# A change to a kernel

A Trainium2 kernel in raw Bass. Each change is traced through the code before it is run; then its result is given, and at the end why.

## The inputs

From the reference program:

~~~python
D_MODEL = 1024
BATCH = 1
SEQ = 1024
DEPTH = 1
N_META = 16
HGRN_HEAD_V = 128
HGRN_WIDTH = D_MODEL // 2
HGRN_HEADS = HGRN_WIDTH // HGRN_HEAD_V
HGRN_EXPAND = 128
HGRN_KDIM = HGRN_HEADS * HGRN_EXPAND
CHUNK = 64
POOL_WINDOWS = (2, 4, 8, 16)
POOL_GROUPS = len(POOL_WINDOWS)
POOL_WIDTH = D_MODEL // 2
POOL_GROUP_DIM = POOL_WIDTH // POOL_GROUPS
D_FF = 2816
CONV_WIDTH = 3
EPS = 1e-6
LOG_FLOOR = 1e-30
SPLITS = (HGRN_KDIM, HGRN_KDIM, HGRN_WIDTH, HGRN_WIDTH, POOL_WIDTH, D_MODEL, D_MODEL)
IN_COLS = sum(SPLITS)
ATT_HEADS = 8
ATT_KV_HEADS = 2
ATT_HEAD_DIM = 64
ATT_GROUP = ATT_HEADS // ATT_KV_HEADS
WINDOW = 128
BLOCK = 128
ML_HEADS = 4
ML_HEAD_DIM = 128
ML_CHUNK = 64
CONV_WIDTH_2 = 4
MEM_LEN = 256
X_HEADS = 4
X_HEAD_DIM = 128
N_GROUPS = 4
EXPERTS_PER_GROUP = 8
N_EXPERTS = N_GROUPS * EXPERTS_PER_GROUP
TOP_K = 2
D_EXPERT = 512
MOE_BLOCK = 128
ATT_Q = ATT_HEADS * ATT_HEAD_DIM
ATT_KV = ATT_KV_HEADS * ATT_HEAD_DIM
ML_W = ML_HEADS * ML_HEAD_DIM
def setup_inputs(seed=0):
    out = dict(first_inputs(seed))
    for name, value in second_inputs(seed + 1).items():
        if name != "x":
            out[name + "_2"] = value
    return out
def setup_inputs(seed=0):
    import zlib
    import numpy as np
    out = dict(_drawn_inputs(seed))
    spreads = {}
    factors = {'ffn_conv_b': 3.187,
     'conv_b_2': 7.349,
     'att_sinks_2': 3.051,
     'norm_att_out_2': 5.505,
     'norm_ml_out_2': 5.01,
     'norm_cross_2': 8.0,
     'norm_mem_2': 8.0,
     'norm_ffn_2': 4.099,
     'b_router_group_2': 5.819,
     'b_router_expert_2': 6.589,
     'norm_final_2': 2.815}
    for name, (base, spread) in spreads.items():
        noise = np.random.default_rng([zlib.crc32(name.encode()), seed]).standard_normal(out[name].shape)
        drawn = base * np.exp(spread * noise) if base else spread * noise
        out[name] = __import__('jax').numpy.asarray(drawn.astype(out[name].dtype))
    for name, factor in factors.items():
        out[name] = (out[name] * factor).astype(out[name].dtype)
    return out
~~~

## The kernel

This version passes the check below. Parts that the changes do not touch are left out, as marked.

~~~python
from contextlib import ExitStack
import concourse.bass as bass
from concourse import mybir
F32 = mybir.dt.float32
F32R = mybir.dt.float32r
I32 = mybir.dt.int32
U32 = mybir.dt.uint32
ALU = mybir.AluOpType
ACT = mybir.ActivationFunctionType
AX = mybir.AxisListType
ds = bass.ds
P = 128
D = 1024
KD = D // P
SEQ = 1024
META = 16
HEAD = P - META
WIDE = SEQ + P
CHUNKS = WIDE // P
HALF = 4
TAPS = 3
LIVE = SEQ + TAPS - 1
# ... lines 23 to 27 left out
BANK = 512
LINE = 32
STREAM = 34 * LINE
# ... lines 31 to 34 left out
LIVES = ((0, 342), (342, 342), (684, 342))
# ... lines 36 to 42 left out
ML_H = 4
# ... lines 44 to 51 left out
def sems(ctx, nc, stage, names):
    return [nc.alloc_semaphore(name=f"{stage}_{n}") for n in names.split()]
def free(n):
    return n + 1
def ready(n):
    return n + 3
def buffer(ctx, nc, name, shape, dt=F32, side="left"):
    return ctx.enter_context(nc.sbuf_tensor(name, shape, dt, side=side))
# ... lines 60 to 74 left out
VEC = vec_columns()
def product(pe, out, w, x, c, n, made=None):
    (wh, wl), (xh, xl) = w, x
# ... lines 78 to 88 left out
def tiles_of(x):
    return [x[:, t, :] for t in range(x.shape[1])]
class Weights:
    def __init__(self, ctx, nc, name, used, raw, hi, lo):
        self.loaded0, self.loaded1, self.hi_made, self.lo_made = sems(ctx, nc, name, "w_in0 w_in1 w_hi w_lo")
        self.raw, self.hi, self.lo = raw, hi, lo
        self.used = used
    def load(self, sp, n, s, source):
        sp.wait_ge(self.lo_made, free(n))
        sp.dma_start(self.raw[:, s, :, :], source).then_inc((self.loaded0, self.loaded1)[s], 16)
    def high(self, act, n, s, round_):
        loads = 16
        act.wait_ge((self.loaded0, self.loaded1)[s], loads * round_ + loads)
        act.wait_ge(self.used, free(n))
        act.copy(self.hi[:, s, :, :], self.raw[:, s, :, :]).then_inc(self.hi_made, 1)
    def low(self, pool, n, s):
        pool.wait_ge(self.hi_made, n + 1)
        pool.tensor_tensor(self.lo[:, s, :, :], self.raw[:, s, :, :], self.hi[:, s, :, :], ALU.subtract).then_inc(self.lo_made, 1)
# ... lines 107 to 125 left out
def stage_load(nc, ctx, A, K, bank, h0, u, h0_dram, v_d, raw, w_in, early):
    (meta_in, gain_in, rows_in, rows_zero, ident_zero, ident_made, eps_made, made, turned, squared, rstd_made, scaled, x_turned, xn_turned, low_kept,
     high_kept, u_hi, u_lo, stored, first_hi, wv_hi, wv_lo, vmm, v_kept, v_out0, v_out1, zeros_made, zeros_out) = sems(
# ... lines 129 to 133 left out
    ident, ones, vec, level, causal, sums_d = (K[n] for n in ("ident", "ones", "vec", "level", "causal", "reset"))
    lower, eps = K["lower"], K["eps"]
    uh, ul = u
    x = A["x"]
    BLOCKS = NB + 1
    with ExitStack() as inner:
# ... lines 140 to 143 left out
        sq = buffer(inner, nc, "l_sq", [P, D])
# ... lines 145 to 167 left out
        def _(sp):
            def load(b):
                if b in (RING - 1, RING):
                    sp.wait_ge(wv_lo, b)
                sp.dma_start(xs[:, (b - 1) % RING, :], x[0, (b - 1) * P:b * P, :]).then_inc(x_in[b - 1], 16)
            def store(g):
                sp.wait_ge(low_kept, 2 * g + 3)
                sp.wait_ge(high_kept, 2 * g + 3)
                cols = slice(META + 2 * g * P if g else 0, META + (2 * g + 2) * P)
# ... lines 177 to 386 left out
def stage_hgrn_in(nc, ctx, A, K, bank, u, q_d, k_d, lf_d, raw, wh, wl, w_in, early):
    hi_made, lo_made, mm, taken, lb_made, chain, small, fixed, logged, q_out0, q_out1, kf_made, kf_out0, kf_out1 = sems(
# ... lines 389 to 394 left out
    with ExitStack() as inner:
# ... lines 396 to 405 left out
        def _(sp):
            def load(n):
                if n >= 4:
                    sp.wait_ge(lo_made, n - 3)
                c = first_column(n)
                sp.dma_start(raw[:, n % 2, :, :], w[:, :, c * P:(c + 1) * P]).then_inc(w_in[n % 2], 16)
# ... lines 412 to 442 left out
            def high(n):
                act.wait_ge(w_in[n % 2], 16 * (n // 2) + 16)
                if n >= 4:
                    act.wait_ge(mm, n - 1)
                act.copy(wh[:, n % 2, :, :], raw[:, n % 2, :, :]).then_inc(hi_made, 1)
# ... lines 448 to 479 left out
            def low(n):
                dve.wait_ge(hi_made, n - 1)
                dve.tensor_tensor(wl[:, n % 2, :, :], raw[:, n % 2, :, :], wh[:, n % 2, :, :], ALU.subtract).then_inc(lo_made, 1)
# ... lines 483 to 526 left out
def stage_recur(nc, ctx, A, K, bank, u, q_d, k_d, lf_d, v_d, o, sig_d, pool_d, raw, wh, wl, pool_rows, proj):
# ... lines 528 to 530 left out
    (w0, w1, hi_made, lo_made, dmm, kept, sig_out0, sig_out1, pool_chain, pooled, pool_out, pool_in, proj_in) = sems(
        ctx, nc, "g", "w0 w1 hi_made lo_made dmm kept sig_out0 sig_out1 pool_chain pooled pool_out pool_in proj_in")
    lf_in, qk_in, v_in, w_in, sig_out = (lf0, lf1), (qk0, qk1), (v0, v1), (w0, w1), (sig_out0, sig_out1)
# ... lines 534 to 537 left out
    LAST = CHUNKS - 1
# ... lines 539 to 541 left out
    with ExitStack() as inner:
# ... lines 543 to 552 left out
        flat = pool_rows[:, :, :].rearrange("p g t -> p (g t)")
# ... lines 554 to 569 left out
        def _(sp):
            def weights(n):
# ... lines 572 to 574 left out
            def decays(c):
                if c >= 2:
                    sp.wait_ge(summed, c - 1)
                sp.dma_start(lfc[:, c % 2, :], lf_d[c].rearrange("p h t -> p (h t)")).then_inc(lf_in[c % 2], 16)
# ... lines 579 to 673 left out
        def _(dve):
# ... lines 675 to 680 left out
            def low(n):
                dve.wait_ge(hi_made, n + 1)
                dve.tensor_tensor(wl[:, n % 2, :, :], raw[:, n % 2, :, :], wh[:, n % 2, :, :], ALU.subtract).then_inc(lo_made, 1)
# ... lines 684 to 686 left out
            def differences(c, first, end):
# ... lines 688 to 692 left out
                for l in range(first, min(end, LEVELS)):
                    left, right = halves(b[:, :], l)
# ... lines 695 to 779 left out
        def _(act):
# ... lines 781 to 790 left out
            def high(n):
                act.wait_ge(w_in[n % 2], 16 * (n // 2))
                act.copy(wh[:, n % 2, :, :], raw[:, n % 2, :, :]).then_inc(hi_made, 1)
# ... lines 794 to 814 left out
            def turn(c):
                act.wait_ge(turned, c + 1)
                act.copy(kdt[:, :], KV[:, :]).then_inc(kd_kept, 1)
            def output(c):
                act.wait_ge(o_mm, c + 1)
                if c == 0:
                    act.copy(o[:, :, 0:P - FIRST], heads(OUT[:, :])[:, :, FIRST:P]).then_inc(o_kept, 1)
                else:
                    act.copy(o[:, :, P - FIRST + (c - 1) * P:P - FIRST + c * P], heads(OUT[:, :])).then_inc(o_kept, 1)
            act.sem_inc(hi_made, 2)
# ... lines 825 to 827 left out
            for c in range(CHUNKS):
                for l in range(GROUPS):
                    i = GROUPS * c + l
                    if l == GROUPS - 1:
                        keep(i + FIRST_PARTS - 1)
                        turn(c)
                        continue
                    keep(i + FIRST_PARTS - 1)
                    if l == 0 and c:
                        output(c - 1)
# ... lines 838 to 848 stand in the diff
    w_pool = A["w_branch_pool"][0].rearrange("(k p) n -> p k n", p=P)
    oh, ol = tiles_of(op[0]), tiles_of(op[1])
    ph, pl = tiles_of(pz)[0:HALF], tiles_of(pz)[HALF:]
    zl = tiles_of(pz)
    UNITS = 2 * KD
    NP = len(LIVES)
    SUMS = NP * HALF
    with ExitStack() as inner:
        raw = buffer(inner, nc, "b_w", [P, 2, HALF, P])
        wh = buffer(inner, nc, "b_w_hi", [P, 2, HALF, P], F32R)
        wl = buffer(inner, nc, "b_w_lo", [P, 2, HALF, P], F32R)
        gate = buffer(inner, nc, "b_gate", [P, 2, LIVE])
        sq = buffer(inner, nc, "b_sq", [P, 2, 342])
# ... lines 862 to 864 left out
        def _(sp):
            def weights(n):
# ... lines 867 to 870 left out
            def gates(n):
                if n - 2 >= KD:
                    sp.wait_ge(z_made, n - 1 - KD)
                elif n >= 2:
                    sp.wait_ge(b_made, NP * (n - 1))
                sp.dma_start(gate[:, n % 2, :], sig_d[HALF + (KD if n < KD else 0) + n % KD]).then_inc(g_in[n % 2], 16)
            weights(0)
            weights(1)
            sp.dma_start(z[:, HALF:, :], sig_d[0:HALF].rearrange("g p t -> p g t")).then_inc(sig_in, 16)
            gates(0)
            gates(1)
# ... lines 882 to 887 stand in the diff
                n = LIVES[q % NP][1]
                if q >= 2:
                    pe.wait_ge(logs, q - 1)
                pe.wait_ge(sq_made, q + 1)
                pe.matmul(bank[6 + q % 2][:, 0:n], ones[:, :], sq[:, q % 2, 0:n], start=True, stop=True).then_inc(sums, 1)
            def unit(n):
                x = (ph, pl) if n < KD else (oh, ol)
                pe.wait_ge(lo_made, n + 1)
                for j, (c, size) in enumerate(LIVES):
                    e = NP * n + j
                    if e < SUMS:
                        sum_part(e)
                    if 6 <= e < NP * KD + 6:
                        pe.wait_ge(b_made, e - 5)
                    elif e >= 6:
                        pe.wait_ge(a_made, e - 5 - NP * KD)
                    made = p_lo if e == 0 else a_lo if e == NP * KD else None
                    product(pe, bank[NP * (n % 2) + j][:, 0:size], (wh[:, n % 2], wl[:, n % 2]), x, c, size, made).then_inc(mm, 1)
# ... lines 906 to 915 left out
        def _(act):
            act.preload_act_table_set(LN_EXP)
            def high(n):
                act.wait_ge(w_in[n % 2], 16 * (n // 2) + 16)
                if n >= 2:
                    act.wait_ge(mm, NP * (n - 1))
                act.copy(wh[:, n % 2, :, :], raw[:, n % 2, :, :]).then_inc(hi_made, 1)
# ... lines 923 to 948 left out
            for e in range(NP * UNITS):
                n, j = divmod(e, NP)
# ... lines 951 to 954 left out
                if e > NP and e % NP == 1 and e // NP <= HALF:
                    head_high(e // NP - 1)
                if j == NP - 1:
                    if n + 2 < UNITS:
                        high(n + 2)
# ... lines 960 to 967 stand in the diff
                dve.wait_ge(hi_made, n + 1)
                dve.tensor_tensor(wl[:, n % 2, :, :], raw[:, n % 2, :, :], wh[:, n % 2, :, :], ALU.subtract).then_inc(lo_made, 1)
            def norm(q):
                h, (c, n) = q // NP, LIVES[q % NP]
# ... lines 972 to 975 left out
            def gate_head(h):
                dve.wait_ge(normed, NP * h + NP)
# ... lines 978 to 980 left out
                dve.wait_ge(a_hi, h + 1)
                dve.tensor_tensor(ol[h], o[:, h, :], oh[h], ALU.subtract).then_inc(a_lo, 1)
# ... lines 983 to 988 stand in the diff
                for j, (c, n) in enumerate(LIVES):
                    m = dve.scalar_tensor_tensor(pl[g][:, c:c + n], bank[NP * (g % 2) + j][:, 0:n], scale, ph[g][:, c:c + n], ALU.mult, ALU.subtract)
# ... lines 991 to 993 left out
            for e in range(NP * UNITS):
                n, j = divmod(e, NP)
                c, size = LIVES[j]
                if e > NP and e % NP == 2 and e // NP <= HALF:
# ... lines 998 to 1003 stand in the diff
                if n < KD:
                    if n >= HALF and j == 0:
                        dve.wait_ge(gated, n - HALF + 1)
                    dve.tensor_tensor(z[:, n, c:c + size], part, product_part, ALU.mult).then_inc(b_made, 1)
                else:
                    dve.tensor_tensor(part, part, product_part, ALU.mult).then_inc(a_made, 1)
                if e < SUMS:
                    norm(e)
# ... lines 1012 to 1047 stand in the diff
                sp.dma_start(raw[:, e, :, :], ffn_source(A, e)[:, :, 0:P]).then_inc(w_in[e], 16)
            for s in range(2):
                sp.wait_ge(h_in[s], 8 * KD)
        @block.tensor
        def _(pe):
            pe.sem_inc(mm, 2)
            def tile(n, s):
                pe.wait_ge(wt.lo_made, ready(n))
                pe.wait_ge(kept, free(n))
                for j, (c, w_) in enumerate(splits):
                    m = product(pe, bank[ns * s + j][:, 0:w_], wt.pair(s), x, c, w_)
                m.then_inc(mm, 1)
# ... lines 1060 to 1062 left out
            pe.wait_ge(kept, ready(KD - 2))
            pe.wait_ge(added, ready(KD - 2))
            for j, (c, w_) in enumerate(splits):
                pe.matmul(bank[FIRST_SUMS[j]][:, 0:w_], K["ones"][:, :], acc[:, c:c + w_], start=True, stop=False)
            pe.wait_ge(squared, ready(KD - 1))
            for j, (c, w_) in enumerate(splits):
                pe.matmul(bank[FIRST_SUMS[j]][:, 0:w_], K["ones"][:, :], sq[:, 1, c:c + w_], start=False, stop=True)
# ... lines 1070 to 1075 stand in the diff
                    for j, (c, n) in enumerate(splits):
                        m = dve.tensor_copy(y[:, ds(2 * i + s, 1), c:c + n], bank[ns * s + j][:, 0:n])
                    m.then_inc(kept, 1)
        @block.scalar
        def _(act):
            act.sem_inc(squared, 2)
            def square(n, s):
# ... lines 1083 to 1093 stand in the diff
            act.preload_act_table_set(LN_EXP)
        @block.gpsimd
# ... lines 1096 to 1103 stand in the diff
                if n == KD - 1:
                    continue
                pool.wait_ge(squared, ready(n))
                if n == 0:
                    pool.tensor_copy(acc[:, :], sq[:, 0, :]).then_inc(added, 1)
                else:
                    pool.wait_ge(added, ready(n - 1))
                    pool.tensor_tensor(acc[:, :], acc[:, :], sq[:, n % 2, :], ALU.add).then_inc(added, 1)
def stage_ffn(nc, ctx, A, K, bank, y, acc, h, h_store, u, inner_, raw, w_in, wh, wl, down_raw, down_in):
    (hi_g, hi_u, lo_g, lo_u, first_lo, gmm, umm, g_kept, conv1, conv2, conv3, gelu_made, weighed, inner_made, logs, rstd_made, scaled,
     h_made, sq_made, sq_used, u_hi, u_lo, logs2, rstd2, stored, down_hi) = sems(
        ctx, nc, "f", "hi_g hi_u lo_g lo_u first_lo gmm umm g_kept conv1 conv2 conv3 gelu_made weighed inner_made logs rstd_made scaled "
        "h_made sq_made sq_used u_hi u_lo logs2 rstd2 stored down_hi")
    hi_made, lo_made = (hi_g, hi_u), (lo_g, lo_u)
    vec, ones, eps = K["vec"], K["ones"], K["eps"]
# ... lines 1119 to 1121 left out
    after = [vec[:, VEC["ffn_pre"] + k:VEC["ffn_pre"] + k + 1] for k in range(KD)]
    uh, ul = u
    with ExitStack() as inner:
        g = buffer(inner, nc, "f_gate", [P, LIVE])
        sq = inner_[:, :, :].rearrange("p k t -> p (k t)")[:, 0:2 * LIVE].rearrange("p (s t) -> p s t", s=2)
# ... lines 1127 to 1129 left out
        def _(sp):
            def load(n):
                for e in range(2):
                    sp.wait_ge(lo_made[e], n + 1)
                    sp.dma_start(raw[:, e, :, :], sources[e][:, :, ds(n * P, P)]).then_inc(w_in[e], 16)
# ... lines 1135 to 1154 left out
        def _(pe):
            def tile(n, s):
# ... lines 1157 to 1162 left out
                pe.wait_ge(inner_made, free(n))
                for j, (c, w) in enumerate(SEQS):
                    m = product(pe, bank[3 + 2 * s + j][:, 0:w], (wh[:, 1], wl[:, 1]), u, TAPS - 1 + c, w)
                m.then_inc(umm, 1)
            def first(e, splits, at, shift, k, done):
                for j, (c, w) in enumerate(splits):
                    out, cols = bank[at + j][:, 0:w], slice(shift + c, shift + c + w)
                    pe.matmul(out, wh[:, e, k, :], uh[k][:, cols], start=k == 0, stop=False)
                    pe.matmul(out, wh[:, e, k, :], ul[k][:, cols], start=False, stop=False)
                    m = pe.matmul(out, wl[:, e, k, :], uh[k][:, cols], start=False, stop=k == KD - 1)
# ... lines 1173 to 1182 stand in the diff
                    m = pe.matmul(bank[5 + j][:, 0:n], ones[:, :], sq[:, k % 2, c:c + n], start=k == 0, stop=k == KD - 1)
                m.then_inc(sq_used, 1)
                pe.wait_ge(u_lo, k + 1)
                first(0, LIVES, 0, 0, k, gmm)
                first(1, SEQS, 3, TAPS - 1, k, umm)
            pe.wait_ge(logs2, len(LIVES))
# ... lines 1189 to 1193 left out
        def _(act):
            def high(e, n):
                act.wait_ge(w_in[e], 16 * n + 16)
                act.copy(wh[:, e, :, :], raw[:, e, :, :]).then_inc(hi_made[e], 1)
# ... lines 1198 to 1207 left out
            inverse_root(act, [bank[FIRST_SUMS[j]][:, 0:n] for j, (c, n) in enumerate(LIVES)], [rstd[:, c:c + n] for c, n in LIVES],
                         eps[:, 0:1], logs, rstd_made)
            high(0, 0)
# ... lines 1211 to 1219 stand in the diff
            act.preload_act_table(ACT.Gelu_apprx_tanh)
            with act.Fori(0, KF - 1) as n:
                step(n, True)
            act.wait_ge(gmm, KF)
            act.wait_ge(down_in[0], 16)
            act.copy(wh[:, 0, :, :].rearrange("p k n -> p (k n)"), down_raw[:, 0, :]).then_inc(down_hi, 1)
            step(KF - 1, False)
        @block.vector
        def _(dve):
            dve.sem_inc(g_kept, 1)
            dve.sem_inc(inner_made, 2)
            dve.sem_inc(conv3, 1)
# ... lines 1232 to 1234 left out
            def low(k):
                dve.wait_ge(u_hi, k + 1)
                dve.scalar_tensor_tensor(ul[k], h[:, k, :], after[k], uh[k], ALU.mult, ALU.subtract).then_inc(u_lo, 1)
            def tile(n, s):
# ... lines 1239 to 1251 left out
                dve.tensor_tensor(part, part, token[:, TAPS - 1:LIVE], ALU.mult).then_inc(weighed, 1)
# ... lines 1253 to 1261 left out
            dve.wait_ge(rstd_made, len(LIVES))
            scale(0)
            add(0)
# ... lines 1265 to 1274 stand in the diff
            low(KD - 1)
            dve.wait_ge(rstd2, len(LIVES))
            dve.wait_ge(h_made, KD)
            tile(0, 0)
            tile(1, 1)
            dve.wait_ge(stored, 16 * (KD // 2))
# ... lines 1281 to 1286 stand in the diff
    w = A["ffn_w_down"][0]
    PAIRS_K = KF // 2
    with ExitStack() as inner:
        xh = buffer(inner, nc, "d_x_hi", [P, 2, BANK], F32R)
        xl = buffer(inner, nc, "d_x_lo", [P, 2, BANK], F32R)
        sqs = buffer(inner, nc, "d_sq", [P, 4, BANK])
        block = inner.enter_context(nc.Block())
        @block.sync
        def _(sp):
            for half in range(2):
                with sp.Fori(1 - half, PAIRS_K) as i:
                    for s in range(2):
                        sp.wait_ge(lo_made, free(KF * half + 2 * i + s))
                        sp.dma_start(raw[:, s, :], w[ds((2 * i + s) * P, P), :]).then_inc(w_in[s], 16)
                if half == 0:
                    sp.dma_start(h[:, :, :], h_load).then_inc(h_in, 16)
            sp.wait_ge(h_in, 16)
        @block.tensor
        def _(pe):
            pe.sem_inc(used, 2)
            def step(half, k, s, first=False, last=False):
                pe.wait_ge(lo_made, ready(KF * half + k))
                for j in range(KD):
                    if first and half:
                        pe.wait_ge(kept, j + 1)
# ... lines 1312 to 1315 left out
                    if last:
                        m.then_inc(mm, 1)
                if last:
                    pe.wait_ge(mm, KD * (half + 1))
                    pe.sem_inc(used, 1)
                else:
                    m.then_inc(used, 1)
            for half in range(2):
                step(half, 0, 0, first=True)
                step(half, 1, 1)
                with pe.Fori(1, PAIRS_K - 1) as i:
                    for s in range(2):
# ... lines 1328 to 1339 stand in the diff
            def low(half, k, s, made=False):
                dve.wait_ge(hi_made, KF * half + k + 1)
                part = hidden[:, ds(k, 1), half * BANK:(half + 1) * BANK].rearrange("p a t -> p (a t)")
                if not made:
                    dve.tensor_tensor(wl[:, s, :], raw[:, s, :], wh[:, s, :], ALU.subtract)
                dve.tensor_tensor(xl[:, s, :], part, xh[:, s, :], ALU.subtract).then_inc(lo_made, 1)
            def keep(half):
                for j in range(KD):
                    dve.wait_ge(mm, KD * half + j + 1)
                    dve.tensor_copy(y[j][:, half * BANK:(half + 1) * BANK], bank[j][:, :]).then_inc(kept, 1)
# ... lines 1350 to 1362 left out
        def _(act):
            def high(half, k, s, n_in, made=False):
                act.wait_ge(used, free(KF * half + k))
                if not made:
                    act.wait_ge(w_in[s], 16 * n_in)
                    act.copy(wh[:, s, :], raw[:, s, :])
                part = hidden[:, ds(k, 1), half * BANK:(half + 1) * BANK].rearrange("p a t -> p (a t)")
                act.copy(xh[:, s, :], part).then_inc(hi_made, 1)
            def square(half):
                for j in range(KD):
# ... lines 1373 to 1376 left out
                    act.activation(sqs[:, n % 4, :], y[j][:, half * BANK:(half + 1) * BANK], ACT.Square).then_inc(squared, 1)
# ... lines 1378 to 1390 left out
        @block.gpsimd
        def _(pool):
            for half in range(2):
# ... lines 1394 to 1400 stand in the diff
                        pool.tensor_copy(part, sqs[:, n % 4, :]).then_inc(added, 1)
                    else:
                        pool.wait_ge(added, n)
                        pool.tensor_tensor(part, part, sqs[:, n % 4, :], ALU.add).then_inc(added, 1)
# ... lines 1405 to 1409 left out
def stage_in2(nc, ctx, A, K, bank, y, h, h_store, u, qa, ka, va, qk, vm, og, cols, dist, sinks, rows_d):
    (gin0, gin1, w0, w1, misc, g_hi, g_lo, g_used, gmm, sig_made, g_kept, hi_made, lo_made, mm, taken, conv, conv_used, cleared,
     gates_made, rturned, act_rows, rows, aturned, cols_made, rows_out, made, logs, rstd_made, scaled, h_made, sq_made, sq_used, u_hi, u_lo, logs2,
     rstd2, turned2, rcol_made, stored) = sems(
# ... lines 1414 to 1416 left out
    g_in, w_in = (gin0, gin1), (w0, w1)
    ident, vec, reset, ones, eps = K["ident"], K["vec"], K["reset"], K["ones"], K["eps"]
# ... lines 1419 to 1425 left out
    uh, ul = u
    with ExitStack() as inner:
        raw = buffer(inner, nc, "i_raw", [P, KD * WIDTHS2[0]])
        wh = buffer(inner, nc, "i_w_hi", [P, KD * WIDTHS2[0]], F32R)
        wl = buffer(inner, nc, "i_w_lo", [P, KD * WIDTHS2[0]], F32R)
# ... lines 1431 to 1442 left out
        sq = [og[:, 2 * j:2 * j + 2, :].rearrange("p c t -> p (c t)") for j in range(2)]
# ... lines 1444 to 1580 left out
            def high(n):
                act.wait_ge(w_in[n % 2], LOADS[n])
                if n < 2:
                    act.wait_ge(gmm, NB)
                else:
                    act.wait_ge(mm, n - 1)
                act.copy(slot(wh, n), slot(raw, n)).then_inc(hi_made, 1)
# ... lines 1588 to 1643 left out
            def low(n):
                dve.wait_ge(hi_made, n + 1)
                dve.tensor_tensor(slot(wl, n), slot(raw, n), slot(wh, n), ALU.subtract).then_inc(lo_made, 1)
# ... lines 1647 to 1753 left out
def stage_mixers(nc, ctx, A, K, bank, qa, ka, va, qk, vm, og, cols, dist, sinks, rows_d, mk, mv, mem_rows, w_in):
# ... lines 1755 to 1765 left out
    ident, ones, vec, eps, causal = (K[n] for n in ("ident", "ones", "vec", "eps", "causal"))
# ... lines 1767 to 1771 left out
    LAST = NB - 1
    with ExitStack() as inner:
# ... lines 1774 to 1839 left out
        def _(pe):
# ... lines 1841 to 1850 left out
            def decays(c):
                if c:
                    pe.wait_ge(state, c + 1)
                for h in range(ML_H):
                    m = pe.matmul(M[:, head(h)], qk[:, 4 + h, chunk(c)], qk[:, h, chunk(c)], start=True, stop=True)
                m.then_inc(fmm, 1)
# ... lines 1857 to 1896 left out
            def write(c):
                pe.wait_ge(kw_made, c + 1)
                for h in range(ML_H):
                    if h == ML_H - 1:
# ... lines 1901 to 1908 stand in the diff
                        if n:
                            pe.wait_ge(hb_kept, n)
                        else:
                            pe.wait_ge(kw_made, 1)
                    if g >= 2:
                        pe.wait_ge(pt_kept, 4 * n + g - 1)
                    pe.wait_ge(exped, 8 * n + 2 * g + 2)
                    for r in range(4):
                        m = pe.transpose(T[1 - g % 2][:, r * P:(r + 1) * P], lg[:, n % 2, 2 * g + r // 2, (r % 2) * P:(r % 2 + 1) * P], ident[:, :])
                    m.then_inc(turned, 1)
# ... lines 1919 to 1955 left out
            for i in range(NB):
# ... lines 1957 to 1965 left out
                    memory_project(i - 1)
                write(i)
                if i < LAST:
# ... lines 1969 to 1986 stand in the diff
        @block.vector
        def _(dve):
            def logits(n, groups):
                d = dist[:, 0 if n == 0 else 1, :]
                dve.wait_ge(scored, 4 * n + groups[1] + 1)
                for g in groups:
# ... lines 1993 to 2019 left out
            def weights(c):
# ... lines 2021 to 2124 left out
        def _(act):
            act.preload_act_table_set(LN_EXP)
            def decays(c):
                s = c % 2
                act.wait_ge(rm_made, 2 * c + 2)
                act.activation(ws[:, s, :], ws[:, s, :], ACT.Exp).then_inc(wexp, 1)
                for h in range(ML_H):
                    x = act.activation(bc[:, s, 0, head(h)], bc[:, s, 0, head(h)], ACT.Exp, bias=cols[:, 0, c, h:h + 1])
                x.then_inc(dec, 1)
                act.activation(bc[:, s, 1, :], bc[:, s, 1, :], ACT.Exp).then_inc(gate_made, 1)
# ... lines 2135 to 2218 left out
    to = raw.rearrange("p (k n) -> p k n", k=KD)
    for e in range(2):
        half = source[e * 4 * DH:(e + 1) * 4 * DH, :].rearrange("(j d) n -> d j n", d=DH)
        sp.dma_start(to[e * DH:(e + 1) * DH, 0:4, :], half).then_inc(w_in, 16)
    sp.dma_start(to[:, 4:KD, :], source[8 * DH:, :].rearrange("(k p) n -> p k n", p=P)).then_inc(w_in, 16)
def stage_out2(nc, ctx, A, K, bank, qa, h, h_load, uh, ul, acc, raw, wh, wl, w_in):
    (w_hi, w_lo, mm, made, u_hi, squared, added, x_hi, x_lo, x_used, first_lo, ha_low, ha_high, hb_low, hb_high) = sems(
        ctx, nc, "wo2", "w_hi w_lo mm made u_hi squared added x_hi x_lo x_used first_lo ha_low ha_high hb_low hb_high")
# ... lines 2227 to 2229 left out
    after = [vec[:, VEC["norm_cross"] + k:VEC["norm_cross"] + k + 1] for k in range(KD)]
# ... lines 2231 to 2239 left out
    with ExitStack() as inner:
        xh, xl = (buffer(inner, nc, "wo2" + n, [P, KD, BANK], F32R) for n in ("_x_hi", "_x_lo"))
        sq = buffer(inner, nc, "wo2_sq", [P, 2, BANK])
        block = inner.enter_context(nc.Block())
        @block.sync
        def _(sp):
            def load(n):
                sp.wait_ge(w_lo, n - 1)
                load_out2(sp, A, raw[:, n % 2, :], w_in[n % 2], place(n)[1])
# ... lines 2249 to 2325 left out
            def high(n):
                loads = OUT2_LOADS * (n // 2 + 1) if n < TILES else OUT2_LOADS * KD + 16
                act.wait_ge(w_in[n % 2], loads)
                act.wait_ge(mm, free(n))
                act.copy(wh[:, n % 2, :], raw[:, n % 2, :]).then_inc(w_hi, 1)
# ... lines 2331 to 2351 left out
            def low(n):
                pool.wait_ge(w_hi, n + 1)
                pool.tensor_tensor(wl[:, n % 2, :], raw[:, n % 2, :], wh[:, n % 2, :], ALU.subtract).then_inc(w_lo, 1)
# ... lines 2355 to 2367 left out
def stage_cross(nc, ctx, A, K, bank, h, uh, ul, acc, mk, mv, raw, first_hi, first_lo, w_in, wr, br, router_gain):
# ... lines 2369 to 2372 left out
    ident, ones, eps, vec = K["ident"], K["ones"], K["eps"], K["vec"]
# ... lines 2374 to 2377 left out
    LAST = (0, 1, 2, 3, 4, 5, 7, 6)
    with ExitStack() as inner:
        later = [buffer(inner, nc, n, [P, 2, D], F32R) for n in ("x_w_hi2", "x_w_lo2")]
        wh = [first_hi[:, 0, :], first_hi[:, 1, :], later[0][:, 0, :], later[0][:, 1, :]]
        wl = [first_lo[:, 0, :], first_lo[:, 1, :], later[1][:, 0, :], later[1][:, 1, :]]
# ... lines 2383 to 2416 left out
        def _(pe):
# ... lines 2418 to 2432 left out
            def turn(n):
                pe.wait_ge(probs, n + 1)
                for g in range(2):
                    if n:
                        pe.wait_ge(pt_kept, 2 * n - 1 + g)
                    for r in range(4):
                        m = pe.transpose(bank[4 + g][:, r * P:(r + 1) * P], pr[:, n % 2, 2 * g + r // 2, (r % 2) * P:(r % 2 + 1) * P], ident[:, :])
                    m.then_inc(turned, 1)
# ... lines 2441 to 2558 left out
            def high(n):
                act.wait_ge(w_in[n % 2], OUT2_LOADS * KD + 16 * (n // 2 + 1))
                if n >= 4:
                    act.wait_ge(qmm, n + 1)
                act.copy(wh[n % 4], raw[:, n % 2, :]).then_inc(hi_made, 1)
# ... lines 2564 to 2610 left out
def stage_route(nc, ctx, A, K, bank, h, gates, assigned, token, table, xn_d, wr, br, gain, raw, pieces_in):
    (turned, x_kept, x_half, lmm, squared, roots, xn_made, stored_a, stored_b, stored_c, stored_d, rmm, cnt, iotas, rows, act_rows, marked, weighed, listed, lt_kept, l_turned) = sems(
        ctx, nc, "r", "turned x_kept x_half lmm squared roots xn_made stored_a stored_b stored_c stored_d rmm cnt iotas rows act_rows marked weighed listed lt_kept l_turned")
    ident, ones, eps, lower = (K[n] for n in ("ident", "ones", "eps", "lower"))
# ... lines 2615 to 2620 left out
    with ExitStack() as inner:
        sq = buffer(inner, nc, "r_sq", [P, D])
# ... lines 2623 to 2632 left out
        before = buffer(inner, nc, "r_before", [P, NB, NE])
# ... lines 2634 to 2735 left out
        def _(dve):
# ... lines 2737 to 2832 left out
            flat = sf[:, :, :].rearrange("p j b -> p (j b)")
# ... lines 2834 to 2868 left out
def stage_experts(nc, ctx, A, K, bank, assigned, token, table, xn_d, y_d, raw, pieces_in, h, gates, out):
# ... lines 2870 to 2874 left out
    all_stored, gain_in, first, mixed, squared, normed, out_stored = sems(ctx, nc, "o2", "all_stored gain_in first mixed squared normed out_stored")
    loaded = sems(ctx, nc, "o2", " ".join(f"in{r}" for r in range(RAW)))
    ident, eps = K["ident"], K["eps"]
    with ExitStack() as inner:
        wh = buffer(inner, nc, "k_w_hi", [P, SPLIT, PIECE], F32R)
        wl = buffer(inner, nc, "k_w_lo", [P, SPLIT, PIECE], F32R)
# ... lines 2881 to 2888 left out
        sq = buffer(inner, nc, "y_sq", [P, D])
# ... lines 2890 to 2892 left out
        to = buffer(inner, nc, "k_to", [P, 2], I32)
# ... lines 2894 to 2903 left out
        def _(sp):
            loops = sp.value_load(table[0:1, PAIRS:PAIRS + 1], min_val=NE // 2 - 1, max_val=MAXB // 2 - 1)
            def load(turn, r, e, j):
                sp.wait_ge(lo_made, RAW * turn + r - RAW + 1)
                sp.dma_start(raw[:, r, :], expert_piece(A, e, j)).then_inc(pieces_in[r], 16)
# ... lines 2909 to 3060 left out
            def high(turn, r, q, fresh=False):
                n = RAW * turn + r
                act.wait_ge(pieces_in[r], 16 * turn + 16)
                if not fresh:
                    act.wait_ge(used, n - SPLIT + 1)
                act.copy(wh[:, q, :], raw[:, r, :]).then_inc(hi_made, 1)
# ... lines 3067 to 3120 left out
            def low(turn, r, q):
                dve.wait_ge(hi_made, RAW * turn + r + 1)
                dve.tensor_tensor(wl[:, q, :], raw[:, r, :], wh[:, q, :], ALU.subtract).then_inc(lo_made, 1)
# ... lines 3124 to 3185 left out
def program(nc, A, out):
# ... lines 3187 to 3189 left out
    sig_d = nc.dram_tensor("gate_scratch", [5 * HALF, P, LIVE], F32).ap()
    pool_d = nc.dram_tensor("pool_scratch", [HALF, P, LIVE], F32).ap()
# ... lines 3192 to 3196 left out
    with ExitStack() as ctx:
        K = constants(ctx, nc)
        buffer(ctx, nc, "edge", [P, 2 * LINE - 8], side="right")
        bank = [ctx.enter_context(nc.psum_tensor(f"bank{j}", [P, BANK], F32)) for j in range(8)]
        before = nc.snapshot_sems()
        with ExitStack() as gated:
            with ExitStack() as inputs:
                u_pair = tuple(buffer(inputs, nc, n, [P, KD, ROWS], F32R, side="right") for n in ("u_hi", "u_lo"))
                with ExitStack() as weights:
                    raw = buffer(weights, nc, "p_w", [P, 2, KD, P], side="right")
                    w_in = sems(ctx, nc, "p", "w_in0 w_in1")
# ... lines 3208 to 3212 left out
                    u_pair = [tiles_of(b) for b in u_pair]
                    wh, wl = (buffer(weights, nc, n, [P, 2, KD, P], F32R, side="right") for n in ("p_w_hi", "p_w_lo"))
                    with first:
                        stage_hgrn_in(nc, ctx, A, K, bank, u_pair, q_d, k_d, lf_d, raw, wh, wl, w_in, early)
                    o = buffer(gated, nc, "o", [P, HALF, LIVE])
                    pool_rows = buffer(gated, nc, "pooled", [P, HALF, LIVE])
                    proj = buffer(gated, nc, "pool_proj", [P, HALF, P])
# ... lines 3220 to 3230 stand in the diff
            down_raw = buffer(ffn, nc, "d_raw", [P, 2, D])
            down_in = sems(ctx, nc, "d", "w_in0 w_in1")
            with ExitStack() as squared:
                flat, size = hidden[:, :, :].rearrange("p k t -> p (k t)"), KD * LIVE
                h1, y = (flat[:, KF * SEQ - n * size:KF * SEQ - (n - 1) * size].rearrange("p (k t) -> p k t", t=LIVE) for n in (2, 1))
                acc = buffer(squared, nc, "mixed_squares", [P, STREAM])[:, 0:LIVE]
                raw = buffer(squared, nc, "f_raw", [P, 2, KD, P])
# ... lines 3238 to 3244 stand in the diff
            gates = buffer(ctx, nc, "gates", [P, 2 * NB], side="right")
            assigned = buffer(ctx, nc, "assigned", [P, MAXB + 2], I32, side="right")
            token = buffer(ctx, nc, "token", [P, MAXB + 2], I32, side="right")
            table = buffer(ctx, nc, "table", [1, 64], I32, side="right")
            h = buffer(ctx, nc, "qk", [P, KD, SEQ], side="right")
            att, mixers = ExitStack(), ExitStack()
            qa = buffer(att, nc, "qa", [P, 4, SEQ], side="right")
            vm = buffer(mixers, nc, "vm", [P, NB * ML_H * VW], side="right")
            ka = buffer(mixers, nc, "ka", [P, WIDE], side="right")
# ... lines 3254 to 3258 left out
        with mixers:
            og = buffer(mixers, nc, "og", [P, NB, BANK], side="right")
            cols = buffer(mixers, nc, "gate_columns", [P, 2, NB, ML_H], side="right")
# ... lines 3262 to 3272 left out
        with memory:
            uh, ul = (buffer(memory, nc, n, [P, 2, KD, BANK], F32R) for n in ("u_cross_hi", "u_cross_lo"))
            acc = buffer(memory, nc, "stream_squares", [P, SEQ])
# ... lines 3276 to 3309 left out
~~~

## The check

Each version is built for the chip and then run in the instruction-level simulator with its race detector on. The run must end, and the outputs must be finite and agree with the reference within bounds. A version can fail by a data race, a semaphore race, a deadlock, NaN or inf, wrong values, a read of memory that it has not written, or a refusal by the build. The simulator fills memory that was never written with NaN and refuses most reads of bytes that still belong to an earlier tile.

## Change 1, to the kernel above

~~~diff
--- before.py
+++ after.py
@@ -838,11 +838,13 @@
                     if c + 1 < CHUNKS and l == (1 if c == 0 else 4):
                         exponentials(c + 1)
             output(LAST)
-def stage_branches(nc, ctx, A, K, bank, o, sig_d, pool_d, op, pz, z, zh, pooled, proj):
+def w_out_tile(A, n):
+    return A["w_out"][0].rearrange("(k p) n -> p k n", p=P)[:, :, n * P:(n + 1) * P]
+def stage_branches(nc, ctx, A, K, bank, o, sig_d, pool_d, op, pz, z, zh, pooled, proj, first_out):
     (w0, w1, g0, g1, sig_in, hi_made, lo_made, ymm, p_hi, p_lo, sq_made, sums, logs, rstd_made, normed, gated, a_hi, a_lo,
-     mm, b_made, a_made, z_made, z_hi) = sems(
+     mm, b_made, a_made, z_made, z_last, z_hi, out_in) = sems(
         ctx, nc, "b", "w0 w1 g0 g1 sig_in hi_made lo_made ymm p_hi p_lo sq_made sums logs rstd_made normed gated a_hi a_lo "
-        "mm b_made a_made z_made z_hi")
+        "mm b_made a_made z_made z_last z_hi out_in")
     w_in, g_in = (w0, w1), (g0, g1)
     ones, vec, eps = K["ones"], K["vec"], K["eps"]
     w_hgrn = A["w_branch_hgrn"][0].rearrange("(k p) n -> p k n", p=P)
@@ -882,6 +884,9 @@
             for n in range(2, UNITS):
                 weights(n)
                 gates(n)
+            for n in range(2):
+                sp.dma_start(first_out[:, n, :].rearrange("p (k n) -> p k n", k=KD), w_out_tile(A, n)).then_inc(out_in, 16)
+            sp.wait_ge(out_in, 32)
         @block.tensor
         def _(pe):
             def sum_part(q):
@@ -960,8 +965,9 @@
                     if n > KD:
                         act.wait_ge(z_made, n - KD)
                         act.copy(zh[n - KD - 1], z[:, n - KD - 1, :]).then_inc(z_hi, 1)
-            act.wait_ge(z_made, KD)
-            act.copy(zh[KD - 1], z[:, KD - 1, :]).then_inc(z_hi, 1)
+            for j, (c, size) in enumerate(LIVES):
+                act.wait_ge(z_last, j + 1)
+                act.copy(zh[KD - 1][:, c:c + size], z[:, KD - 1, c:c + size]).then_inc(z_hi, 1)
         @block.vector
         def _(dve):
             def low(n):
@@ -983,6 +989,14 @@
             def low_z(t):
                 dve.wait_ge(z_hi, t + 1)
                 dve.tensor_tensor(zl[t], z[:, t, :], zh[t], ALU.subtract)
+            def add_last(j):
+                c, size = LIVES[j]
+                dve.wait_ge(a_made, NP * (KD - 1) + j + 1)
+                dve.tensor_tensor(z[:, KD - 1, c:c + size], z[:, KD - 1, c:c + size], gate[:, 1, c:c + size], ALU.add).then_inc(z_last, 1)
+            def low_last(j):
+                c, size = LIVES[j]
+                dve.wait_ge(z_hi, KD + j)
+                dve.tensor_tensor(zl[KD - 1][:, c:c + size], z[:, KD - 1, c:c + size], zh[KD - 1][:, c:c + size], ALU.subtract)
             for g in range(HALF):
                 dve.wait_ge(p_hi, g + 1)
                 scale = vec[:, VEC["pool_scale"] + g:VEC["pool_scale"] + g + 1]
@@ -998,6 +1012,8 @@
                     low_head(e // NP - 1)
                 if j == 0:
                     dve.wait_ge(g_in[n % 2], 16 * (n // 2) + 16)
+                if j == 1 and n >= KD + 2:
+                    low_z(n - KD - 2)
                 dve.wait_ge(mm, e + 1)
                 product_part = bank[NP * (n % 2) + j][:, 0:size]
                 part = gate[:, n % 2, c:c + size]
@@ -1012,36 +1028,42 @@
                     if j == NP - 1:
                         gate_head(n)
                 if j == NP - 1:
-                    if n >= KD:
+                    if KD <= n < UNITS - 1:
                         t = n - KD
                         dve.wait_ge(a_made, NP * t + NP)
                         dve.tensor_tensor(z[:, t, :], z[:, t, :], gate[:, n % 2, :], ALU.add).then_inc(z_made, 1)
                     if n + 2 < UNITS:
                         low(n + 2)
-                    if n >= KD + 2:
-                        low_z(n - KD - 2)
-            low_z(KD - 2)
-            low_z(KD - 1)
+                if n == UNITS - 1:
+                    add_last(j)
+                    if j == 1:
+                        low_z(KD - 2)
+                        low_last(0)
+            low_last(1)
+            low_last(2)
 FFN_WEIGHTS = ("ffn_w_gate", "ffn_w_up")
 FIRST_SUMS = (6, 7, 0)
 def ffn_source(A, e):
     return A[FFN_WEIGHTS[e]][0].rearrange("(k p) n -> p k n", p=P)
-def stage_project(nc, ctx, A, K, bank, name, weights, tiles_in, x, y, acc, splits, h, h_load, raw, w_in, out_raw, wh, wl):
-    mm, kept, squared, added, h_in0, h_in1 = sems(ctx, nc, name, "mm kept squared added h_in0 h_in1")
+def stage_project(nc, ctx, A, K, bank, name, weights, tiles_in, x, y, acc, splits, h, h_load, raw, w_in, out_raw, first_out, squares, wh, wl):
+    mm, kept, squared, added, first_lo, h_in0, h_in1 = sems(ctx, nc, name, "mm kept squared added first_lo h_in0 h_in1")
     h_in = (h_in0, h_in1)
     w = weights.rearrange("(k p) n -> p k n", p=P)
     cols = splits[-1][0] + splits[-1][1]
     ns = len(splits)
     with ExitStack() as inner:
         wt = Weights(ctx, nc, name, mm, out_raw, wh, wl)
-        sq = buffer(inner, nc, name + "_sq", [P, 2, cols])
+        first_raw = first_out[:, :, :].rearrange("p s (k n) -> p s k n", k=KD)
+        sq = squares.rearrange("p (s t) -> p s t", s=2)
         block = inner.enter_context(nc.Block())
         @block.sync
         def _(sp):
             for n in range(KD):
                 s = n % 2
-                wt.load(sp, n, s, w[:, :, n * P:(n + 1) * P])
+                if n >= 4:
+                    sp.wait_ge(wt.lo_made, free(n))
                 if n >= 2:
+                    sp.dma_start(out_raw[:, s, :, :], w[:, :, n * P:(n + 1) * P]).then_inc((wt.loaded0, wt.loaded1)[s], 16)
                     sp.wait_ge(h_in[s], 16 * (n // 2))
                 sp.dma_start(h[:, n, :], h_load[:, n, :]).then_inc(h_in[s], 16)
             for e in range(2):
@@ -1070,6 +1092,9 @@
         @block.vector
         def _(dve):
             dve.sem_inc(kept, 2)
+            for n in range(2):
+                dve.wait_ge(wt.hi_made, n + 1)
+                dve.tensor_tensor(wl[:, n, :, :], first_raw[:, n, :, :], wh[:, n, :, :], ALU.subtract).then_inc(first_lo, 1)
             with dve.Fori(0, KD // 2) as i:
                 for s in range(2):
                     dve.wait_ge(mm, ready(2 * i + s))
@@ -1083,11 +1108,11 @@
                 act.wait_ge(kept, ready(n))
                 act.wait_ge(added, free(n))
                 act.activation(sq[:, s, :], y[:, ds(n, 1), 0:cols], ACT.Square).then_inc(squared, 1)
-            wt.high(act, 0, 0, 0)
-            wt.high(act, 1, 1, 0)
+            for n in range(2):
+                act.copy(wh[:, n, :, :], first_raw[:, n, :, :]).then_inc(wt.hi_made, 1)
             with act.Fori(0, KD // 2 - 1) as i:
                 for s in range(2):
-                    wt.high(act, 2 * i + s + 2, s, i + 1)
+                    wt.high(act, 2 * i + s + 2, s, i)
                     square(2 * i + s, s)
             square(KD - 2, 0)
             square(KD - 1, 1)
@@ -1096,8 +1121,9 @@
         def _(pool):
             pool.sem_inc(added, 2)
             pool.sem_inc(wt.lo_made, 2)
-            wt.low(pool, 0, 0)
-            wt.low(pool, 1, 1)
+            for n in range(2):
+                pool.wait_ge(first_lo, n + 1)
+                pool.sem_inc(wt.lo_made, 1)
             for n in range(KD):
                 if n + 2 < KD:
                     wt.low(pool, n + 2, n % 2)
@@ -1173,10 +1199,10 @@
                 if k == KD - 1:
                     m.then_inc(done, 1)
             pe.sem_inc(umm, 2)
+            pe.sem_inc(sq_used, 2)
             pe.wait_ge(lo_g, 2)
             pe.wait_ge(lo_u, 2)
             pe.wait_ge(logs, len(LIVES))
-            pe.sem_inc(sq_used, 2)
             for k in range(KD):
                 pe.wait_ge(sq_made, k + 1)
                 for j, (c, n) in enumerate(LIVES):
@@ -1211,9 +1237,12 @@
             high(1, 0)
             for k in range(KD):
                 act.wait_ge(h_made, k + 1)
+                if k == 0:
+                    act.mul(uh[k], h[:, k, :], after[k]).then_inc(u_hi, 1)
                 act.wait_ge(sq_used, free(k))
                 act.activation(sq[:, k % 2, :], h[:, k, :], ACT.Square).then_inc(sq_made, 1)
-                act.mul(uh[k], h[:, k, :], after[k]).then_inc(u_hi, 1)
+                if k:
+                    act.mul(uh[k], h[:, k, :], after[k]).then_inc(u_hi, 1)
             act.wait_ge(sq_used, ready(KD - 1))
             inverse_root(act, [bank[5 + j][:, 0:n] for j, (c, n) in enumerate(LIVES)], [token[:, c:c + n] for c, n in LIVES],
                          eps[:, 0:1], logs2, rstd2)
@@ -1265,10 +1294,9 @@
             for e in range(2):
                 dve.wait_ge(hi_made[e], 1)
                 dve.tensor_tensor(wl[:, e, :, :], raw[:, e, :, :], wh[:, e, :, :], ALU.subtract).then_inc(first_lo, 1)
+            low(0)
             for k in range(1, KD):
                 scale(k)
-                if k == 1:
-                    low(0)
                 add(k)
                 if k > 1:
                     low(k - 1)
@@ -1281,6 +1309,7 @@
             with dve.Fori(1, KF // 2) as i:
                 for s in range(2):
                     tile(2 * i + s, s)
+DIRECT = 4
 def stage_down(nc, ctx, A, K, bank, hidden, y, acc, h, h_load, raw, w_in, wh, wl):
     hi_made, lo_made, used, mm, kept, squared, added, h_in = sems(
         ctx, nc, "d", "hi_made lo_made used mm kept squared added h_in")
@@ -1328,12 +1357,16 @@
                         step(half, 2 * i + s, s)
                 step(half, KF - 2, 0)
                 step(half, KF - 1, 1, last=True)
-            for half in range(2):
-                pe.wait_ge(kept, KD + half + 1)
-                pe.wait_ge(added, KD if half == 0 else 2 * KD - 1)
-                pe.matmul(bank[half][:, :], K["ones"][:, :], acc[:, half * BANK:(half + 1) * BANK], start=True, stop=half == 0)
-            pe.wait_ge(squared, 2 * KD)
-            pe.matmul(bank[1][:, :], K["ones"][:, :], sqs[:, (2 * KD - 1) % 4, :], start=False, stop=True)
+            pe.wait_ge(kept, KD + 1)
+            pe.wait_ge(added, KD)
+            pe.matmul(bank[0][:, :], K["ones"][:, :], acc[:, 0:BANK], start=True, stop=True)
+            pe.wait_ge(kept, KD + 2)
+            for n in range(2 * KD - DIRECT, 2 * KD):
+                if n == 2 * KD - 1:
+                    pe.wait_ge(added, 2 * KD - DIRECT)
+                    pe.matmul(bank[1][:, :], K["ones"][:, :], acc[:, BANK:2 * BANK], start=False, stop=False)
+                pe.wait_ge(squared, n + 1)
+                pe.matmul(bank[1][:, :], K["ones"][:, :], sqs[:, n % 4, :], start=n == 2 * KD - DIRECT, stop=n == 2 * KD - 1)
         @block.vector
         def _(dve):
             dve.sem_inc(lo_made, 2)
@@ -1394,7 +1427,7 @@
                 part = acc[:, half * BANK:(half + 1) * BANK]
                 for j in range(KD):
                     n = KD * half + j
-                    if n == 2 * KD - 1:
+                    if n >= 2 * KD - DIRECT:
                         continue
                     pool.wait_ge(squared, n + 1)
                     if j == 0:
@@ -1901,8 +1934,8 @@
                         pe.wait_ge(hmade, c + 1)
                     m = pe.matmul(change(h), kw[:, head(h)], with_sum(c, h), start=True, stop=True)
                 m.then_inc(umm, 1)
-            def turn(n):
-                for g in range(4):
+            def turn(n, groups):
+                for g in groups:
                     if g == 0 and n:
                         pe.wait_ge(scaled, n)
                     if g == 1:
@@ -1969,18 +2002,18 @@
                     scores(i + 1, (2, 3))
                 if i == 0:
                     memory_turn(2)
+                turn(i, (0, 1))
                 if i:
                     att_sums(i - 1)
-                turn(i)
+                turn(i, (2, 3))
                 if i < LAST:
+                    decays(i + 1)
                     keys(i + 1)
                 weigh(i)
                 spread_inverse(i)
                 if i == 0:
                     memory_turn(3)
-                if i < LAST:
-                    decays(i + 1)
-                else:
+                if i == LAST:
                     memory_project(i)
             h_back(LAST)
             att_sums(LAST)
@@ -3220,11 +3253,12 @@
                     stage_recur(nc, ctx, A, K, bank, u_pair, q_d, k_d, lf_d, v_d, o, sig_d, pool_d, raw, wh, wl, pool_rows, proj)
             end_part(nc, before)
             z_pair = ExitStack()
+            first_out = buffer(z_pair, nc, "w_out_first", [P, 2, D], side="right")
             zh = buffer(z_pair, nc, "z_hi", [P, KD, LIVE], F32R, side="right")
             zl = buffer(z_pair, nc, "z_lo", [P, KD, LIVE], F32R, side="right")
             op = tuple(buffer(gated, nc, n, [P, HALF, LIVE], F32R) for n in ("o_hi", "o_lo"))
             z = buffer(gated, nc, "z", [P, KD, LIVE])
-            stage_branches(nc, ctx, A, K, bank, o, sig_d, pool_d, op, zl, z, tiles_of(zh), pool_rows, proj)
+            stage_branches(nc, ctx, A, K, bank, o, sig_d, pool_d, op, zl, z, tiles_of(zh), pool_rows, proj, first_out)
         with ExitStack() as ffn:
             hidden = buffer(ffn, nc, "hidden", [P, KF, SEQ])
             wh, wl = (buffer(ffn, nc, n, [P, 2, KD, P], F32R) for n in ("f_w_hi", "f_w_lo"))
@@ -3238,7 +3272,7 @@
                 w_in = sems(ctx, nc, "f", "wg_in wu_in")
                 with z_pair:
                     stage_project(nc, ctx, A, K, bank, "wo1", A["w_out"][0], KD, (tiles_of(zh), tiles_of(zl)), y, acc, LIVES, h1, h0_d[:, :, SKIP:],
-                                  raw, w_in, down_raw[:, :, :].rearrange("p s (k n) -> p s k n", k=KD), wh, wl)
+                                  raw, w_in, down_raw[:, :, :].rearrange("p s (k n) -> p s k n", k=KD), first_out, flat[:, 0:2 * LIVE], wh, wl)
                 with ExitStack() as pair:
                     u_pair = tuple(tiles_of(buffer(pair, nc, n, [P, KD, STREAM], F32R, side="right")[:, :, LEAD:LEAD + LIVE]) for n in ("u_ffn_hi", "u_ffn_lo"))
                     stage_ffn(nc, ctx, A, K, bank, y, acc, h1, h1_d, u_pair, hidden, raw, w_in, wh, wl, down_raw, down_in)
~~~

### Trace

1. Hunks in diff order.
 - `stage_branches`: semaphores `z_last`, `out_in`; two SP loads into `first_out`; `z[:, 7]` handled in three pieces; `low_z` moved from j=2 to j=1.
 - `stage_project`: tiles 0 and 1 come from `first_out`, their low parts from DVE through `first_lo`; `sq` lies in `hidden`; load waits and rounds shift.
 - `stage_ffn`: `sq_used` is primed earlier; `uh[0]` and `low(0)` come earlier.
 - `stage_down`: `DIRECT = 4`; squares 12 to 15 go to bank 1 directly.
 - `stage_mixers`: `turn` is split round `att_sums`; `decays(i + 1)` precedes `keys(i + 1)`.
 - `program`: `first_out` on the right, `flat[:, 0:2 * LIVE]` as squares.

2. Semaphore unpacking. The branch tuple and its string both end `z_made z_last z_hi out_in` after the same prefix. The project tuple and string both read `mm kept squared added first_lo h_in0 h_in1`. No name is shifted.

3. `z_made` now reaches 7, since `KD <= n < UNITS - 1` covers t=0..6. Does any printed waiter need 8? `gates(15)` waits for 6. ACT at unit 15 waits for `n - KD` = 7. The old wait for `KD` is removed. None is left short.

4. `low_z` at j=1. At n=10, `low_z(0)` waits for `z_hi` 1, given by ACT at the end of unit 9 after `z_made` 1 from the end of DVE unit 8. At n=15, `low_z(5)` waits for 6, given at ACT unit 14 after `z_made` 6. Neither needs DVE to go further. It overwrites `pz[t]`, which held `ph`/`pl`. DVE at n=10, j=0 already waited for `mm` 31, above the 24 products of the pooled half, so PE has finished those reads.

5. Last tile. `add_last(j)` waits for `a_made` 21+j+1, exactly what e=45+j produces, and uses `gate[:, 1]`, the slot of n=15. After j=1, `low_z(6)` needs `z_hi` 7: ACT at unit 15 waits only for `z_made` 7, present since DVE unit 14. `low_last(0)` needs `z_hi` 8: ACT's first tail copy follows `z_last` 1, already issued. Pieces 1 and 2 need 9 and 10, given after `z_last` 2 and 3. DVE posts `z_last` 3 in trip j=2 before the two trailing calls. Could ACT read a piece while DVE adds another? The ranges 0..342, 342..684 and 684..1026 are disjoint. No cycle appears, though ACT lines 951 to 954 are left out.

6. `first_out`. The two loads fill slots 0 and 1, each raising `out_in` by 16, and SP waits only for the full 32. That is the safe use of one semaphore for two DMAs in flight together: the Trainium skill's DMA page warns that intermediate values say nothing about one transfer. ACT reads in the next block, after SP's wait and the block's end. The buffer is in `z_pair`, alive until after `stage_project`. Both views are 8 by 128 per partition, matching `w_out_tile`.

7. Weight pipeline. Primed `lo_made` is 2. DVE waits for `hi_made` n+1, writes `wl` slots 0 and 1, and raises `first_lo`; Pool waits for it and raises `lo_made` to 3 and 4. PE tile 0 waits for `ready(0)` = 3, tile 1 for 4. Pool's `low` of tile 2 waits for `hi_made` 3, whose ACT copy waits for `used` 3, tile 0's product. Slot reuse is closed.

8. Loads. Tiles 2 and 3 go into `out_raw` with no wait, but it has no earlier reader now. Tile 4 waits for `lo_made` 5, which is tile 2's low part, itself after its high part. `wt.high(act, 2 * i + s + 2, s, i)` waits for 16, 32, 48 for tiles 2, 4, 6; each slot gets exactly three loads. Tile 6 waits for `lo_made` 7, tile 4's. The count matches.

9. Squares in `hidden`. `h1` starts at 22528 - 2·8208 = 6112 elements; the squares end at 2052. No overlap with `h1` or `y`. The next stage takes its own `sq` on those columns in a later block.

10. Space. In project, 8208 bytes of `wo1_sq` leave and 8192 of `first_out` arrive: 16 bytes fewer. In branches, with `edge` left aside, the printed left buffers are 100544 + 12288 + 8208 + 2736 = 123776 bytes, and the right 65664 + 8192 = 73856, in all 197632. Project, with `edge` left aside too, has 127232 + 73856 = 201088, above that. Up to three lines (862 to 864) may hold a small buffer, which does not clearly exceed a stage already fitting.

11. FFN. Does priming `sq_used` early expose a bank? PE still waits for `logs` before any sum matmul; only ACT's write of `sq` is released, and ACT is already past its own inverse root. `low(0)` waits for `u_hi` 1, given after `h_made` 1 from `add(0)`, which DVE issues before. ACT's prior `high` calls need only loads. `low(0)` reading `h` is covered by the same chain. PE takes `sq_made` 1 and then `u_lo` 1, with no cycle.

12. Down. Pool now adds n=0..11, so `added` ends at 12 = `2 * KD - DIRECT`. PE starts bank 1 with n=12 (`start` true), accumulates 13 and 14, then `acc`, then n=15 with `stop`. `kept` 10 frees bank 1 first. Slots n%4 for 12..15 are 0..3, each written once after its last Pool reader if ACT waits for `added` n-3 (9..12); that wait is among lines 1373 to 1376, left out. A wait of that form is satisfiable. Every square is counted once: 8..11 in `acc`, 12..15 direct.

13. Mixers. `turn(i, (0, 1))` keeps its waits `scaled, n` and `hb_kept, n`; groups 2 and 3 keep `pt_kept, 4 * n + g - 1`, so at n=1 group 2 waits for 5, one new copy of `T[1]`. Could `scaled` for i-1 need `att_sums(i - 1)`, now later? `spread_inverse(i - 1)` is issued in the previous trip, which is the natural source of scaling; the body of `att_sums` and its bank are left out. No printed line makes that cycle.

14. `decays(i + 1)` waits for `state` i+2. `write(i)`, which raises `umm`, precedes it on PE, so an update from that product can happen. Whether DVE reaches it before needing `weigh(i)` lies in left-out lines, as does the last reader of `M`. Its guard travels with the call. On the last trip only `memory_project` remains, as before.

15. Weighing: every fully printed count closes, including the riskiest new access, ACT's unguarded read of `first_raw`, closed by `sp.wait_ge(out_in, 32)` and the block's end. The remaining doubt is the PE reordering in the mixers, where a deadlock or bank race could hide. The forecast is a pass.

Verdict before the run: it passes the check (chance of passing: 77 in 100).

### Result

The version passed the check.

## Why change 1 passed

A near version failed with a semaphore race:

~~~text
SemaphoreRace: Pool (I-6931) increments semaphore 138:wo1_w_lo from 4 to 5 and is not ordered after PE (I-6710)'s wait for it >= 4, which can be met by DVE (I-6802) (incremented it to 4) and also by this update: on hardware the wait may pass after either.
~~~

From that version to this one:

~~~diff
--- before.py
+++ after.py
@@ -1047,5 +1047,5 @@
     return A[FFN_WEIGHTS[e]][0].rearrange("(k p) n -> p k n", p=P)
 def stage_project(nc, ctx, A, K, bank, name, weights, tiles_in, x, y, acc, splits, h, h_load, raw, w_in, out_raw, first_out, squares, wh, wl):
-    mm, kept, squared, added, h_in0, h_in1 = sems(ctx, nc, name, "mm kept squared added h_in0 h_in1")
+    mm, kept, squared, added, first_lo, h_in0, h_in1 = sems(ctx, nc, name, "mm kept squared added first_lo h_in0 h_in1")
     h_in = (h_in0, h_in1)
     w = weights.rearrange("(k p) n -> p k n", p=P)
@@ -1093,8 +1093,7 @@
         def _(dve):
             dve.sem_inc(kept, 2)
-            dve.sem_inc(wt.lo_made, 2)
             for n in range(2):
                 dve.wait_ge(wt.hi_made, n + 1)
-                dve.tensor_tensor(wl[:, n, :, :], first_raw[:, n, :, :], wh[:, n, :, :], ALU.subtract).then_inc(wt.lo_made, 1)
+                dve.tensor_tensor(wl[:, n, :, :], first_raw[:, n, :, :], wh[:, n, :, :], ALU.subtract).then_inc(first_lo, 1)
             with dve.Fori(0, KD // 2) as i:
                 for s in range(2):
@@ -1122,4 +1121,8 @@
         def _(pool):
             pool.sem_inc(added, 2)
+            pool.sem_inc(wt.lo_made, 2)
+            for n in range(2):
+                pool.wait_ge(first_lo, n + 1)
+                pool.sem_inc(wt.lo_made, 1)
             for n in range(KD):
                 if n + 2 < KD:
~~~

The easiest place to break is `wt.lo_made` in `stage_project`, because the low parts of tiles 0 and 1 are now made on DVE and those of tiles 2 to 7 on Pool. PE waits for tile 1 with `pe.wait_ge(wt.lo_made, ready(n))`, a wait for 4.

In the near version DVE raised `wt.lo_made` itself, to 3 and 4, and Pool raised it afterwards for tile 2. Pool's tile 2 waits for `hi_made` 3. The ACT copy behind that waits only for tile 2's load and tile 0's product, and neither needs DVE's tile 1. Pool's increment could therefore supply the fourth count while `wl` slot 1 is unfinished. The message names this pair: Pool (I-6931) raising `wo1_w_lo` from 4 to 5, not ordered after PE (I-6710)'s wait for 4, which DVE (I-6802) can also meet.

Here DVE raises `first_lo`. Pool runs `pool.wait_ge(first_lo, n + 1)` and then `pool.sem_inc(wt.lo_made, 1)`, and primes the 2 as well. Every increment comes from Pool in program order, so value 4 always means that DVE finished tile 1, and tile 2 can only bring 5. The deciding rule: an increment that could also meet a wait in place of one that the wait counted must be ordered after the wait or after the increments that the wait counted. The run on a chip is not run.

The trace in hindsight. Step 7 decided the matter: it followed DVE to `first_lo`, Pool to 3 and 4, and PE's waits for 3 and 4. It closed slot reuse but did not say why DVE may not raise `wt.lo_made` itself, so the central risk was closed only in part; step 15 ranked the read of `first_raw` as riskiest instead.

Steps 5, 12, 13 and 14 rested partly on left-out lines, and "the natural source of scaling" in step 13 was a guess. The pass settles for the simulator the doubts about space, a deadlock in the mixers, the slots of `sqs` and the readers of `M`.

To carry over. When the first tiles' producer moves to another engine while later tiles keep the old one, check whether both raise the semaphore that the consumer waits on. Check too that the later engine's increment cannot stand in for the missing one.
